# A change to a kernel

A Trainium2 kernel in raw Bass. Each change is traced through the code before it is run; then its result is given, and at the end why.

## The inputs

From the reference program:

~~~python
D_MODEL = 2048
BATCH = 1
SEQ = 256
DEPTH = 2
N_EVEN = (DEPTH + 1) // 2
N_ODD = DEPTH // 2
Q_BLOCK = 128
EPS = 1e-6
NEG_INF = -1e30
NSA_HEADS = 8
NSA_KV_HEADS = 2
NSA_GROUP = NSA_HEADS // NSA_KV_HEADS
NSA_HEAD_DIM = 128
CMP_LEN = 32
CMP_STRIDE = 16
CMP_HIDDEN = 256
SLC_LEN = 64
SLC_TOPN = 16
WINDOW = 512
MLA_HEADS = 8
MLA_Q_RANK = 512
MLA_KV_RANK = 512
MLA_NOPE = 128
MLA_ROPE = 64
MLA_V = 128
ROPE_THETA = 10000.0
FOX_HEADS = 16
FOX_HEAD_DIM = D_MODEL // FOX_HEADS
REL_BUCKETS = 32
REL_MAX_DIST = 4096
FFN_HIDDEN = ((8 * D_MODEL + 2) // 3 + 255) // 256 * 256
EVEN_SPLITS = (NSA_HEADS * NSA_HEAD_DIM, 3 * 2 * NSA_KV_HEADS * NSA_HEAD_DIM, 3 * NSA_HEADS,
               MLA_Q_RANK, MLA_KV_RANK, MLA_ROPE)
EVEN_IN = sum(EVEN_SPLITS)
EVEN_MIX = NSA_HEADS * NSA_HEAD_DIM + MLA_HEADS * MLA_V
FOX_SPLITS = (D_MODEL, D_MODEL, D_MODEL, FOX_HEADS, D_MODEL)
FOX_IN = sum(FOX_SPLITS)
kernel_name = 'hybrid_nsa_mla_fox_trunk'
~~~

The reference program's inputs, by name, type and shape:

~~~text
x: float32 [1, 256, 2048]
c: float32 [1, 2048]
positions: int32 [1, 256]
rel_bias: float32 [32, 8]
ada_w: float32 [2, 2048, 12288]
ada_b: float32 [2, 12288]
norm_mix: float32 [2, 2048]
norm_ffn: float32 [2, 2048]
ffn_w1: float32 [2, 2048, 5632]
ffn_w3: float32 [2, 2048, 5632]
ffn_w2: float32 [2, 5632, 2048]
even_w_in: float32 [1, 2048, 3672]
even_w_out: float32 [1, 2048, 2048]
nsa_gate_b: float32 [1, 24]
nsa_cmp_pos_k: float32 [1, 32, 128]
nsa_cmp_w1_k: float32 [1, 4096, 256]
nsa_cmp_w2_k: float32 [1, 256, 128]
nsa_cmp_pos_v: float32 [1, 32, 128]
nsa_cmp_w1_v: float32 [1, 4096, 256]
nsa_cmp_w2_v: float32 [1, 256, 128]
mla_q_norm: float32 [1, 512]
mla_w_uq: float32 [1, 512, 1536]
mla_kv_norm: float32 [1, 512]
mla_w_ukv: float32 [1, 512, 2048]
fox_w_in: float32 [1, 2048, 8208]
fox_w_out: float32 [1, 2048, 2048]
fox_f_b: float32 [1, 16]
fox_q_norm: float32 [1, 128]
fox_k_norm: float32 [1, 128]
final_norm: float32 [2048]
~~~

## The kernel

This version passes the check below. Parts that the changes do not touch are left out, as marked.

~~~python
from contextlib import ExitStack
import numpy as np
import concourse.bass as bass
import concourse.mybir as mybir
F32, F32R, BF16, I32 = mybir.dt.float32, mybir.dt.float32r, mybir.dt.bfloat16, mybir.dt.int32
ALU, ACT, AX = mybir.AluOpType, mybir.ActivationFunctionType, mybir.AxisListType
P, T, D, FF = 128, 256, 2048, 5632
KT = D // P
EPS, NEG = 1e-6, -1e30
RING = 4
SH1, SC1, G1, SH2, SC2, G2 = range(6)
GATES = ((0, G1), (0, G2), (1, G1), (1, G2))
GATE_OF = {"out0": 0, "down00": 1, "down01": 1, "down02": 1, "out1": 2, "down10": 3, "down11": 3, "down12": 3}
N_CMP, CMP_LEN, CMP_STRIDE = 15, 32, 16
NSA_SCALE, MLA_SCALE, FOX_SCALE = 128 ** -0.5, 192 ** -0.5, 128 ** -0.5
ADA_ORDER = [((layer, seg), kt) for layer, seg, a, b in (
    (0, G1, 0, 16), (0, SC2, 0, 16), (0, SH2, 0, 16), (0, G2, 0, 16),
    (1, SH1, 0, 8), (1, SC1, 0, 16), (1, SH1, 8, 16), (1, SC2, 0, 16), (1, G1, 0, 16), (1, SH2, 0, 16), (1, G2, 0, 16))
    for kt in range(a, b)]
ADA_DONE = {vec: n + 1 for n, (vec, kt) in enumerate(ADA_ORDER) if kt == KT - 1}
ADA_APART = (1, SH1)
ADA_BEFORE = dict(zip([v for v in ADA_DONE if v != ADA_APART][1:], [v for v in ADA_DONE if v != ADA_APART]))
BUCKET_FROM = [1, 2, 3, 4, 5, 6, 7, 8, 9, 10, 11, 12, 13, 14, 15, 16, 23, 32, 46, 64, 91, 128, 182, 256,
               363, 512, 725, 1024, 1449, 2048, 2897]
# ... lines 25 to 30 stand in the diff
S_PSG, S_PI, S_ALL = 256, 320, 322
def constants():
    c = np.zeros((P, C_ALL), np.float32)
    i = np.arange(P)
    c[:, C_ID:C_ID + P] = np.eye(P)
    c[:, C_UT:C_UT + P] = i[:, None] <= i[None, :]
    c[:, C_ONE:C_ONE + P] = 1.0
    c[:, C_NEG:C_NEG + P] = np.where(i[None, :] > i[:, None], NEG, 0.0)
    c[:, C_THR] = np.tile(np.array([NEG] + BUCKET_FROM, np.float32), 4)
    c[:, C_INV:C_INV + 32] = np.float32(10000.0) ** (-np.arange(32, dtype=np.float32) / np.float32(32))
    end = np.arange(N_CMP) * CMP_STRIDE + CMP_LEN - 1
    for tb in range(2):
        seen = end[None, :] <= (i + P * tb)[:, None]
        c[:, C_CM + 15 * tb:C_CM + 15 * tb + 15] = seen
        c[:, C_CN + 15 * tb:C_CN + 15 * tb + 15] = np.where(seen, 0.0, NEG)
# ... lines 46 to 59 left out
def spread_positions(pos):
    s = np.zeros((P, S_ALL), np.int32)
    s[:, 0:T] = pos[0]
    s[:, S_PSG:S_PI] = np.repeat(pos[0].reshape(64, 4).T, 32, axis=0)
    s[:, S_PI:] = pos[0].reshape(2, P).T
    return s
def tiled(w, starts, n, per=4):
    a = w.reshape(-1, per, P, w.shape[-1])
    return np.ascontiguousarray(np.stack([a[..., s:s + n].transpose(0, 2, 1, 3).reshape(-1, P, per * n) for s in starts]))
def laid_out(a):
    even, fox = a["even_w_in"][0], a["fox_w_in"][0]
    gates = np.concatenate([even[:, 2560:2584], even[:, 3608:3672]], axis=1)
# ... lines 72 to 86 stand in the diff
        self.src, self.nk, self.cols, self.kt0, self.vec, self.kt = src, nk, cols, kt0, vec, kt
        if kind == "a":
            self.vec, self.kt = ADA_ORDER[n]
class Chunk:
    def __init__(self, name, i, units, buf, before):
        self.name, self.i, self.units, self.buf, self.before = name, i, units, buf, before
        self.w = [u for u in units if u.kind == "w"]
# ... lines 94 to 97 left out
    def tick(self, ins, key, by=1):
        ins.then_inc(self.sem, by)
        self.value += by
        self.noted[key] = self.value
# ... lines 102 to 106 left out
class Plan:
# ... lines 108 to 111 left out
    def unit(self, kind, **kw):
        u = Unit(kind, self.s, {"w": self.w, "a": self.a, "r": self.r}[kind], self.w, self.a, self.r, **kw)
        self.s += 1
        self.w += kind == "w"
        self.a += kind == "a"
        self.r += kind == "r"
        self.kinds.append(kind)
        return u
    def chunk(self, name, i, weights, ada=0, buf=None, early=()):
        units, done = [], 0
        for j, (src, nk, cols, kt0) in enumerate(weights):
            units.append(early[j] if j < len(early) else self.unit("w", src=src, nk=nk, cols=cols, kt0=kt0))
            while done < ada * (j + 1) // len(weights):
                units.append(self.unit("a"))
                done += 1
        buf = i % 2 if buf is None else buf
        c = Chunk(name, i, units, buf, self.last[buf])
        self.last[buf] = c.key
        return c
class Up:
    def __init__(self, plan, layer, part, first, n, ada):
        self.vec = ADA_ORDER[plan.a][0] if ada else None
        assert not ada or ADA_ORDER[plan.a][1] == 0
        self.layer, self.first, self.n, self.ada = layer, first, n, ada
# ... lines 136 to 138 left out
        self.s0, self.w0, self.a0, self.before = plan.s, plan.w, plan.a, list(plan.last)
# ... lines 140 to 152 left out
        plan.last = [self.key + ("gate",), self.key + ("up",), None]
    def at(self, kind, j):
        return self.pattern.index((kind, j))
class Machine:
    def __init__(self, nc, t, ctx, known):
        self.nc, self.known, self.signals = nc, known, {}
        self.ctx = ctx
        def sb(name, shape, dt=F32):
            return ctx.enter_context(nc.sbuf_tensor(name, shape, dt))
        def overlay(*groups):
            size, made = 0, []
            for group in groups:
                with ExitStack() as one:
                    made.append([one.enter_context(nc.sbuf_tensor(n, s, d)) for n, s, d in group])
                size = max(size, sum(4 * int(np.prod(s[1:])) for _, s, _ in group))
            sb("room_" + groups[0][0][0], [P, size // 4])
            return made
        self.X = sb("X", [P, 2, D])
# ... lines 171 to 179 stand in the diff
            [("O", [P, 16, T], F32), ("KN", [P, 8, T], F32), ("RP", [P, 2, 8, 64], F32), ("KRO", [P, 2, P], F32),
             ("HCT", [P, 2, 2, 30], F32), ("KCT", [P, 32], F32), ("VCN", [P, 2, P], F32)])
        (self.GHI, self.GLO), (self.PRO,), (self.XT, self.CQH, self.CQL), (_, self.QN), (self.KT_F, self.V_F) = overlay(
            [("GHI", [P, KT, T], F32R), ("GLO", [P, KT, T], F32R)],
            [("PRO", [P, RING, 2048], F32)],
# ... lines 185 to 187 left out
        (self.BIAS, self.NV), (self.MV, self.QRK), (self.QT_F,), (self.WSH, self.WSL), (self.ACC2,) = overlay(
# ... lines 189 to 192 left out
            [("ACC2", [P, D], F32)])
        self.GROW = sb("GROW", [P, D])
# ... lines 195 to 199 left out
        (self.L, self.PT), (_, self.WTL) = overlay(
            [("L", [P, 2, 2, 384], F32), ("PT", [P, 2, 2, 384], F32)],
            [("WTL_ROOM", [P, 1024], F32), ("WTL", [P, 2048], F32R)])
        self.WTH = self.AHI[:, 8:16, :].rearrange("p k t -> p (k t)")
        self.CON = sb("CON", [P, C_ALL])
# ... lines 205 to 207 left out
        self.VC = sb("VC", [P, V_ALL])
        self.COND = sb("COND", [P, KT])
        self.GS = sb("GS", [P, 4, KT])
        self.SHM = sb("SHM", [P, 4, KT])
        self.MD = sb("MD", [P, KT])
# ... lines 213 to 232 left out
        self.ROWS = self.L[:, 1].rearrange("p a b -> p (a b)")[:, 0:512]
# ... lines 234 to 239 left out
        self.CZ = G[:, 1280:1280 + 34 * KT].rearrange("p (k z) -> p k z", z=34)
# ... lines 241 to 248 left out
        self.PS = ctx.enter_context(nc.psum_tensor("PS", [P, 8, 512], F32))
        self.ID, self.UT, self.ONE = (self.CON[:, c:c + P] for c in (C_ID, C_UT, C_ONE))
        self.pro_full = [ctx.enter_context(nc.semaphore(f"pro_full{i}")) for i in range(RING)]
        self.raw_full = [ctx.enter_context(nc.semaphore(f"raw_full{i}")) for i in range(RING)]
# ... lines 253 to 268 left out
    def acc(self, buf):
        return self.PS[:, 2 * buf:2 * buf + 2, :]
# ... lines 271 to 278 left out
    def adder(self, vec):
        return self.ACC2 if vec == ADA_APART else self.ACC
    def make_plan(self, t):
# ... lines 282 to 305 stand in the diff
            for src, nk, cols, kt0 in rows(t["cmp_in"][i], 256, per=8):
                self.cmp_in[i].append(plan.unit("r", src=src, nk=nk, cols=cols, kt0=kt0))
                self.nsa_ada.append(plan.unit("a"))
        self.mla_in = ([plan.chunk("mla", i, rows(t["mla_q"][i], 384), 1, buf=(i + 1) % 2) for i in range(4)]
                       + [plan.chunk("mla", 4 + i, rows(t["mla_kv"][i], 512), (2, 2, 1, 1)[i], buf=(i + 1) % 2) for i in range(4)])
        early, self.out_ada, self.out_order = [[], []], [], []
        for n, count in enumerate((1, 1, 1, 2, 1, 2, 1, 1)):
            src, nk, cols, kt0 = rows(t["even_out"][n % 2], 512)[n // 2]
            early[n % 2].append(plan.unit("w", src=src, nk=nk, cols=cols, kt0=kt0))
            self.out_ada.append([plan.unit("a") for _ in range(count)])
            self.out_order += [early[n % 2][-1]] + self.out_ada[-1]
        self.even_out = [plan.chunk("out0", i, rows(t["even_out"][i], 512), (0, 0, 4, 0)[i], early=early[i] if i < 2 else ()) for i in range(4)]
        def ffn(layer, ada_up, ada_down):
            parts = []
            for k, (first, n) in enumerate(((0, 4), (4, 4), (8, 3))):
# ... lines 321 to 329 left out
        self.fox_kind = [("q", 0), ("k", 0), ("f", 0), ("v", 0)] + [(kind, part) for part in (1, 2, 3) for kind in "qkv"]
        self.fox_at = {kp: s for s, kp in enumerate(self.fox_kind)}
        first = [[], []]
        for g in range(4):
            for s in range(2):
                src, nk, cols, kt0 = rows(t["fox_in"][4 * s], 512)[g]
                first[s].append(plan.unit("w", src=src, nk=nk, cols=cols, kt0=kt0))
        self.fox_in = []
        for s, (kind, part) in enumerate(self.fox_kind):
            weights = [(t["fox_f"], KT, 16, 0)] if kind == "f" else rows(t["fox_in"][4 * "qkv".index(kind) + part], 512)
            self.fox_in.append(plan.chunk("fox", s, weights, 1, buf=2 if kind == "f" else s % 2 if s < 2 else (s + 1) % 2, early=first[s] if s < 2 else ()))
        self.fox_first = sorted(self.fox_in[0].w + self.fox_in[1].w, key=lambda u: u.s)
        self.fox_g = [plan.chunk("fox_g", i, rows(t["fox_in"][12 + i], 512), (3, 2, 3, 2)[i], buf=i % 2) for i in range(4)]
        self.fox_out = [plan.chunk("out1", i, rows(t["fox_out"][i], 512), (3, 3, 3, 0)[i], buf=i % 2) for i in range(4)]
# ... lines 344 to 350 stand in the diff
                          ("out0", 3): (0, SH2), ("out1", 3): (1, SH2)}
        self.in_rows = {k: v for k, v in self.finish_at.items() if v[1] not in (G1, G2)}
        self.ahead = {1: self.ffns[0][0][0].first_units, 2: self.fox_first[:2], 3: self.ffns[1][0][0].first_units}
        self.first_unit = {units[0].n for units in self.ahead.values()}
        self.apart_free = {self.ahead[1][0].n: ("o_ready", 11), self.ahead[2][0].n: ("ada_sum", ((1, SH1), 3)),
# ... lines 356 to 360 left out
        self.norm_of = {"out0": 1, "down02": 2, "out1": 3, "down12": "final"}
        order = [("even_in", i) for i in range(7)]
        order += [("eo", 7)]
        for layer in range(2):
            order += [("norm", 2 * layer + 1, g) for g in range(4)]
            for k in range(3):
                order += [("up", layer, k), ("up", layer, k, "last")]
            if layer == 0:
# ... lines 369 to 374 stand in the diff
        name, i = key[0], key[1]
        if name == "even_in":
            return ("st_copied", key) if i < 3 else ("nv_ready", key) if i < 5 else ("st_ready", key) if i < 7 else ("gk_kept", key)
# ... lines 378 to 402 left out
    def w_view(self, tile, u):
# ... lines 404 to 407 left out
        return tile[:, (u.s if tile is self.RAW else u.n + (u.n in self.swapped)) % (RING if tile is self.RAW else 2), 0:u.nk * u.cols]
def flat(tile):
    return tile.rearrange("p a b -> p (a b)")
def sync_program(block, nc, t, out, m):
    @block.sync
    def _(sp):
        kinds = m.plan.kinds
        def load(u):
            if u.s >= RING:
                if kinds[u.s - RING] == "r":
                    sp.wait_ge(m["row_used"].sem, u.r_before - sum(k == "r" for k in kinds[u.s - RING + 1:u.s]))
                elif kinds[u.s - RING] == "w":
                    sp.wait_ge(m["lo_ready"].sem, u.w_before - sum(k == "w" for k in kinds[u.s - RING + 1:u.s]))
                else:
                    sp.wait_ge(m["ada_used"].sem, u.a_before - sum(k == "a" for k in kinds[u.s - RING + 1:u.s]))
# ... lines 423 to 431 stand in the diff
        def load_chunks(chunks):
            for c in chunks:
                for u in c.units:
                    load(u)
        def load_up(up):
            w1, w3 = t["ffn_1"][up.layer], t["ffn_3"][up.layer]
            layer, seg = up.vec or (0, 0)
            def turn(i, first):
                for j, (kind, n) in enumerate(up.pattern):
                    held, k = up.pattern[j - RING]
                    ago = j < RING
                    if first and ago:
                        sp.wait_ge(m["lo_ready"].sem, up.w0 - (RING - 1 - j))
                    elif held == "w":
                        sp.wait_ge(m["lo_ready"].sem, i * 8 + (up.w0 + k + 1 - 8 * ago))
                    else:
                        sp.wait_ge(m["ada_used"].sem, i * 4 + (up.a0 + k + 1 - 4 * ago))
                    slot = (up.s0 + j) % RING
                    if kind == "a":
                        at = slice(P * n, P * n + P) if first else bass.ds(i * (4 * P) + P * n, P)
                        sp.dma_start(m.RAW[:, slot, :], t["ada_w"][layer][at, D * seg:D * seg + D]).then_inc(m.raw_full[slot], 16)
                    else:
                        at = slice(P * up.first, P * up.first + P) if first else bass.ds(i * P + P * up.first, P)
                        of = m.first_turn[n] if first and up.peel else n
                        sp.dma_start(m.RAW[:, slot, :], (w1 if of < 4 else w3)[of % 4][at, :]).then_inc(m.raw_full[slot], 16)
            turn(0, True)
# ... lines 458 to 467 stand in the diff
        for n, u in enumerate(m.prologue):
            if isinstance(u, tuple):
# ... lines 470 to 472 left out
        load_chunks(m.even_in[3:])
        cmp_units = m.cmp_in[0] + m.cmp_in[1]
        for n, (u, a) in enumerate(zip(cmp_units, m.nsa_ada)):
            load(u)
            load(a)
            if n == 1:
                wait("ss_ready", ("even_in", 6))
                for i, name in enumerate(("nsa_cmp_w2_k", "nsa_cmp_w2_v")):
                    m["w2c_full"].tick(sp.dma_start(m.W2C[:, i], t[name][0].rearrange("(k p) n -> p k n", p=P)), "all", 16)
# ... lines 482 to 485 left out
        for up, down in m.ffns[0]:
# ... lines 487 to 492 left out
        for up, down in m.ffns[1]:
            load_up(up)
            load_chunks(down)
        for tb in range(2):
            for half, name in enumerate(("result", "result_act")):
                cols = slice(1024 * half, 1024 * half + 1024)
                sp.wait_ge(m[name].sem, m[name].at(tb))
                m["stored"].tick(sp.dma_start(out[0, P * tb:P * tb + P, cols], m.X[:, tb, cols]), "all", 16)
        sp.wait_ge(m["stored"].sem, m["stored"].at("all"))
def gpsimd_program(block, nc, t, out, m):
    @block.gpsimd
# ... lines 504 to 510 stand in the diff
                row = t["ada_b"][layer:layer + 1, D * seg + 512 * q:D * seg + 512 * q + 512]
                m["grow_bias"].tick(pool.dma_start(m.GSUM[32 * q:32 * q + 32, :], row.to_broadcast([32, 512])), k, 16)
# ... lines 513 to 517 left out
            m["gate_full"].tick(pool.dma_start(m.GROW[:], row.to_broadcast([P, D])), k, 16)
            wait("gate_full", k)
        pool.wait_ge(m["ada_sum"].sem, m["ada_sum"].at(((1, G2), 3)))
        m["gain_full"].tick(pool.dma_start(m.ACC[:], t["final_norm"].rearrange("(a n) -> a n", a=1).to_broadcast([P, D])), 0, 16)
        pool.wait_ge(m["gain_full"].sem, m["gain_full"].at(0))
def scalar_program(block, nc, t, out, m):
    @block.scalar
    def _(act):
        A = nc.scalar.activation
        def wait(name, key):
            act.wait_ge(m[name].sem, m[name].at(key))
        prepared = set()
        def hi(u):
            if u.s in prepared:
                return
            prepared.add(u.s)
            act.wait_ge(m.raw_full[u.s % RING], 16 * (u.s // RING + 1))
            if u.n in m.apart_free:
                wait(*m.apart_free[u.n])
            elif u.n >= 2 and u.n not in m.beside_ring:
                act.wait_ge(m["w_used"].sem, m.buffer_used(u))
            A(m.w_view(m.WHI, u), m.w_view(m.RAW, u), ACT.Copy).then_inc(m["hi_ready"].sem, 1)
# ... lines 540 to 590 left out
        def keep_x(n, i):
# ... lines 592 to 595 left out
            wait("gs_ready", n)
            for j in range(4):
                kt = 4 * i + j
                src = m.PS[:, 6:8, P * j:P * j + P] if i == 3 else m.tps(i % 2)[:, j, :].rearrange("p (b t) -> p b t", b=2)
                m["xg_kept"].tick(A(m.XG[:, kt, :].rearrange("p (b t) -> p b t", b=2), src, ACT.Copy, scale=m.GS[:, n, kt:kt + 1]), ("norm", n, i))
        def rows_summed(c, n, tb):
            wait("y_added", m.rows_key(c, tb))
# ... lines 603 to 607 left out
        def highs(n, g, tb=None):
# ... lines 609 to 612 left out
            for j in range(4):
                kt = 4 * g + j
# ... lines 615 to 629 left out
        m["con_full"].tick(act.dma_start(m.CON[:], t["const_table"][:, :]), 0, 16)
# ... lines 631 to 634 left out
        m["silu_done"].tick(A(m.COND[:], m.VC[:, V_C:V_C + KT], ACT.Silu), "cond")
        wait("x_full", "all")
        for i in range(4):
# ... lines 638 to 658 stand in the diff
                m["gates_ready"].tick(A(m.GATES[:], m.GATES[:], ACT.Sigmoid), 0)
                return
            chunk_done(c)
            if c.i < 5:
                wait(*(("bias_sum", 5) if c.i < 2 else ("t_done", ("even_in", 0 if c.i == 2 else c.i - 1))))
                m["st_copied"].tick(A(m.S2[:] if c.i == 1 else m.ST[:], m.acc(c.buf), ACT.Copy), c.key)
                if c.i >= 3:
                    m["nv_ready"].tick(A(m.NV[:, c.i - 3], m.acc(c.buf)[:, :, 256:512], ACT.Copy), c.key)
            else:
                squares(c.key, lambda tb: m.acc(c.buf)[:, tb, :], lambda tb: m.S2[:, tb, :])
# ... lines 669 to 700 left out
        wait("t_done", ("even_in", 6))
# ... lines 702 to 732 left out
        c0, c1, c2, c3 = (c.w for c in m.even_out)
# ... lines 734 to 789 left out
        def out_between(c, j):
            n = m.norm_of[c.key[0]]
            if c.i and j == 1:
                wait("y_added", (c.key[0], c.i - 1))
# ... lines 794 to 797 left out
        wait("y_added", ("out0", 0))
# ... lines 799 to 801 left out
        def ffn(parts, key, then, come, norm_in):
            for k, (up, down) in enumerate(parts):
# ... lines 804 to 807 left out
                def hi_at(i, j, apart=False):
                    s = up.at("w", j) if j < 8 else per
                    act.wait_ge(m.raw_full[(up.s0 + s) % RING], i * (16 * per // RING) + 16 * ((up.s0 + s) // RING + 1))
                    act.wait_ge(m["w_used"].sem, up.w0 if apart else i * 8 + (up.w0 + j - 1))
                    A(m.WHI[:, (up.w0 + j) % 2, :], m.RAW[:, (up.s0 + s) % RING, :], ACT.Copy).then_inc(m["hi_ready"].sem, 1)
                silu.loop(up.key + ("base",), up.n)
                def hidden(i, first):
# ... lines 815 to 831 left out
                    A(m.GHI[:, bass.ds(i * 4, 4), :], m.tps(0), ACT.Copy).then_inc(hs.sem, 1)
# ... lines 833 to 850 left out
                for c in down:
# ... lines 852 to 854 left out
                    if up.n == 3 and c.i:
                        wait("y_added", down[c.i - 1].key)
# ... lines 857 to 869 left out
        def fox_first(c):
# ... lines 871 to 878 left out
            kind, part = m.fox_kind[c.i]
# ... lines 880 to 937 left out
def tensor_program(block, nc, t, out, m):
    @block.tensor
    def _(pe):
        mm, turn = nc.tensor.matmul, nc.tensor.transpose
        def wait(name, key):
            pe.wait_ge(m[name].sem, m[name].at(key))
        def product(u_n, nk, cols, stat, dst, first, last, rows=(0, 1), between=None, at=2, apart=False):
            if apart:
                whi, wlo = (w.rearrange("p (k n) -> p k n", n=cols) for w in (m.WTH, m.WTL[:]))
            else:
                whi, wlo = (w[:, u_n % 2, 0:nk * cols].rearrange("p (k n) -> p k n", n=cols) for w in (m.WHI, m.WLO))
# ... lines 949 to 962 left out
        def turned_product(u, stat, dst, first, last):
            whi, wlo = (w[:, u.n % 2, 0:u.nk * u.cols].rearrange("p (k n) -> p k n", n=u.cols) for w in (m.WHI, m.WLO))
# ... lines 965 to 970 left out
        def unit(c, j, stat, ready, rows=(0, 1)):
            u = c.w[j]
            if j == 0 and c.before:
                wait(*m.freed_by(c.before))
            if ready:
                wait(*ready)
            pe.wait_ge(m["lo_ready"].sem, u.n + 1)
            if c.key in (("even_in", 7), ("fox", m.fox_at["f", 0])):
                turned_product(u, stat, m.acc(c.buf)[0:u.cols, 0, 0:T], j == 0, j == len(c.w) - 1).then_inc(m["w_used"].sem, 1)
                return
            ins = product(u.n, u.nk, u.cols, stat, lambda tb: m.acc(c.buf)[0:P if len(rows) == 2 else 30, tb, 0:u.cols],
                          j == 0, j == len(c.w) - 1, rows)
            ins.then_inc(m["w_used"].sem, 1)
# ... lines 984 to 1023 left out
        def x_turn(n, i):
            wait("y_added", ([k for k in m.norm_of if m.norm_of[k] == n][0], i))
# ... lines 1026 to 1033 left out
        def rows_turn(c, n, tb):
            wait("y_added", m.rows_key(c, tb))
# ... lines 1036 to 1048 left out
        def last_two(c, stat, ready):
            n, count = m.norm_of[c.key[0]], len(c.w)
# ... lines 1051 to 1065 left out
        def first_unit(c, n, u_n, dst, beside=None):
            whi, wlo = (w[:].rearrange("p (k n) -> p k n", n=512) for w in (m.WSH, m.WSL))
            for tb in range(2):
                for k in range(4):
                    wait("lo_split", ("norm", n, 0, tb, k))
                    xh, xl = (a[:, k, P * tb:P * tb + P] for a in (m.AHI, m.ALO))
                    mm(dst(tb), xh, whi[:, k, :], start=k == 0, stop=False)
                    mm(dst(tb), xh, wlo[:, k, :], start=False, stop=False)
                    ins = mm(dst(tb), xl, whi[:, k, :], start=False, stop=False)
                if tb == 0:
                    rows_turn(c, n, 1)
                    if n == 2:
                        finish((1, SC2), range(0, 8))
                        spread(n, 1)
                        finish((1, SC2), range(8, KT))
# ... lines 1081 to 1089 stand in the diff
            for k in ks:
                kt = u.kt0 + k
                wait("lo_split", ("norm", 0, kt))
                for tb in range(2):
                    xh, xl = (a[:, kt, P * tb:P * tb + P] for a in (m.AHI, m.ALO))
                    dst = m.acc(c.buf)[:, tb, :]
# ... lines 1096 to 1102 stand in the diff
                if c.key in m.finish_at:
                    if c.i == 3:
                        wait("xg_kept", ("norm", m.norm_of[c.key[0]], 1))
                    (vector_rows if c.key in m.in_rows else finish)(m.finish_at[c.key])
                out = c.key[0] in m.norm_of
                for j, u in enumerate(c.w):
# ... lines 1109 to 1114 left out
                    unit(c, j, stat(c, u), ready(c, j), rows)
                    if out and c.i and j == 0:
                        x_turn(m.norm_of[c.key[0]], c.i - 1)
                    if j == min(1, len(c.w) - 1) and i:
                        after(chunks[i - 1])
                    between(c, j)
# ... lines 1121 to 1127 stand in the diff
            for i in range(16):
                for a in range(3):
                    ins = mm(m.PS[:, 7, 32 * i:32 * i + 32], m.OH[q % 2][:, i, :], m.TBL[:, a].rearrange("p g h -> p (g h)"),
                             start=a == 0, stop=a == 2)
            m["bias_sum"].tick(ins, q)
# ... lines 1133 to 1141 left out
                    ins = turn(m.x_turned(g)[:, j, P * tb:P * tb + P], m.X[:, tb, at:at + P], m.ID)
            m["t_done"].tick(ins, ("norm", 0, g))
        def spread_both():
# ... lines 1145 to 1170 stand in the diff
        wait("cond_spaced", 0)
        mod_rows(0, 0)
        bias_piece(1)
        x_raw(0)
        x_raw(1)
        mod_rows(0, 1)
        spread_both()
# ... lines 1178 to 1204 stand in the diff
        def even_between(c, j):
            if c.i == 3 and j < 3:
                even_after(m.even_in[j])
        run(m.even_in[3:], lambda c, u: halves(m.AHI, m.ALO, u.kt0), lambda c, j: None, even_after, between=even_between)
        def cmp_unit(n):
            i, u = n // 4, m.cmp_in[n // 4][n % 4]
            pe.wait_ge(m.raw_full[u.s % RING], 16 * (u.s // RING + 1))
            for k in range(u.nk):
                g = 32 * (k % 4)
                ins = mm(m.PS[g:g + 32, 0, 256 * i:256 * i + 256], m.BF[:, i, u.kt0 + k, :], m.RAW[:, u.s % RING, 256 * k:256 * k + 256],
                         start=u.kt0 + k < 4, stop=u.kt0 + k >= 28)
# ... lines 1216 to 1261 left out
        wait(*m.freed_by(("even_in", 6)))
        scores(0)
        finish((0, G1))
        wait("gk_kept", ("even_in", 7))
        wait("tf_ready", ("even_in", 6))
# ... lines 1267 to 1271 left out
        wait("gates_in", ("even_in", 7))
# ... lines 1273 to 1380 left out
        def out_unit(i, j, half, within=lambda: None):
# ... lines 1382 to 1386 left out
            whi, wlo = (w[:, u.n % 2, :].rearrange("p (k n) -> p k n", n=512) for w in (m.WHI, m.WLO))
# ... lines 1388 to 1442 left out
        def ffn(parts, come, n_norm):
            for k, (up, down) in enumerate(parts):
# ... lines 1445 to 1451 left out
                def hidden(i, first):
                    for j in range(8):
                        buf, g = divmod(m.first_turn[j] if first else j, 4)
# ... lines 1455 to 1579 left out
        def fox_opening():
            q, k, f = m.fox_in[:3]
            for j, u in enumerate(m.fox_first):
# ... lines 1583 to 1593 left out
                product(u.n, 4, 512, halves(m.AHI, m.ALO, u.kt0), lambda tb: m.acc(c.buf)[:, tb, :], g == 0, g == 3).then_inc(m["w_used"].sem, 1)
# ... lines 1595 to 1599 left out
def vector_program(block, nc, t, out, m):
    @block.vector
    def _(dve):
        V = nc.vector
        TS, TT, STT = V.tensor_scalar, V.tensor_tensor, V.scalar_tensor_tensor
        def wait(name, key):
            dve.wait_ge(m[name].sem, m[name].at(key))
# ... lines 1607 to 1611 left out
        def lo(u):
            if u.s in prepared:
                return
            prepared.add(u.s)
            dve.wait_ge(m["hi_ready"].sem, u.n + 1)
            if u.n >= 2 and u.n not in m.apart_free and u.n not in m.beside_ring:
                dve.wait_ge(m["w_used"].sem, m.buffer_used(u))
            TT(m.w_view(m.WLO, u), m.w_view(m.RAW, u), m.w_view(m.WHI, u).bitcast(F32), ALU.subtract).then_inc(m["lo_ready"].sem, 1)
        def ada(u):
            v, kt, acc = u.vec, u.kt, m.adder(u.vec)
            dve.wait_ge(m.raw_full[u.s % RING], 16 * (u.s // RING + 1))
# ... lines 1623 to 1627 left out
            else:
                dve.wait_ge(m["ada_used"].sem, u.n)
                STT(out=acc[:], in0=raw, scalar=m.COND[:, kt:kt + 1], in1=acc[:], op0=ALU.mult, op1=ALU.add).then_inc(m["ada_used"].sem, 1)
        def finish(v):
            layer, seg = v
# ... lines 1633 to 1640 left out
        def modulate(layer, seg, n, total):
            bias = m.VC[:, V_ADA + 96 * layer + KT * seg:V_ADA + 96 * layer + KT * seg + KT]
# ... lines 1643 to 1647 left out
            else:
# ... lines 1649 to 1652 left out
                dve.wait_ge(m["gs_ready"].sem, m["gs_ready"].value)
# ... lines 1654 to 1710 left out
        for a, (src, rest) in enumerate(((m.DL, m.DL2), (m.DL2, m.DL3), (m.DL3, None))):
# ... lines 1712 to 1725 left out
        def angles():
# ... lines 1727 to 1731 left out
            for part in (6.28125, 0.0019350051879882812, 3.0199159819567e-07):
                link(STT(out=m.ANG[:, 0:2, :], in0=m.ANG[:, 2:4, :], scalar=-part, in1=m.ANG[:, 0:2, :], op0=ALU.mult, op1=ALU.add))
            link(TS(m.ANG[:, 0:2, :], m.ANG[:, 0:2, :], float(np.float32(3.1415925)), float(np.float32(-3.1415925)), ALU.min, ALU.max))
            link(STT(out=m.ANG[:, 2:4, :], in0=m.ANG[:, 0:2, :], scalar=-1.0, in1=m.ANG[:, 0:2, :], op0=ALU.mult, op1=ALU.min))
            m["ang_ready"].tick(TS(m.ANG[:, 2:4, :], m.ANG[:, 2:4, :], np.pi / 2, None, ALU.add), 0)
        def steps(q):
            tb, i0 = (0, 16 * q) if q < 2 else (1, 16 * (q - 2))
            if q >= 2:
                wait("bias_sum", q - 2)
            token = m.POST[:, P * tb:P * tb + P].unsqueeze(1).to_broadcast([P, 16, P])
            edge = m.PSG[:, i0:i0 + 16].unsqueeze(2).to_broadcast([P, 16, P])
            m["oh_ready"].tick(TT(m.OH[q % 2], token, edge, ALU.is_ge), q)
        def modulated(kt):
            if kt >= 4:
                wait("lo_split", ("norm", 0, kt - 4))
# ... lines 1747 to 1763 stand in the diff
        def rooted(g):
            wait("t_done", ("norm", 0, g))
            m["xg_ready"].tick(TT(m.XG[:, 4 * g:4 * g + 4, :], m.x_turned(g), m.RSP.unsqueeze(1).to_broadcast([P, 4, T]), ALU.mult), g)
        def keep_bias(q):
            tb, s0 = (0, 64 * q) if q < 2 else (1, 64 * (q - 2))
            wait("bias_sum", q)
            dst = m.BIAS[:, :, P * tb + s0:P * tb + s0 + 64].rearrange("p h s -> p s h")
            m["bias_kept"].tick(V.tensor_copy(dst, m.PS[:, 7, :].rearrange("p (s h) -> p s h", h=8)), q)
        steps(0)
        spaced()
        steps(1)
        keep_bias(0)
        steps(2)
        inverse_root(("norm", 0), 2, D)
        for tb in range(2):
            ins = TS(m.DG[:, tb, :], m.ID, m.RS[:, 3, tb:tb + 1], None, ALU.mult)
        m["diag_ready"].tick(ins, 0)
        keep_bias(1)
        wait("spread_done", 0)
# ... lines 1783 to 1809 stand in the diff
                m["gk_kept"].tick(V.tensor_copy(m.GK, m.acc(c.buf)[0:88, 0, 0:T]), c.key)
            elif c.i >= 5:
                inverse_root(c.key, 2, 512)
                wait("t_done", m.before_batch[c.key])
                for tb in range(2):
                    m["st_ready"].tick(TS(m.ST[:, tb, :], m.acc(c.buf)[:, tb, :], m.RS[:, 3, tb:tb + 1], None, ALU.mult), c.key)
        def bias_masked():
            dve.wait_ge(m["bias_kept"].sem, m["bias_kept"].value)
            after = m.CON[:, C_NEG:C_NEG + P].unsqueeze(1).to_broadcast([P, 8, P])
# ... lines 1819 to 1821 left out
        def blocks():
            link(V.memset(m.BF[:, :, :, 30:32], 0.0))
# ... lines 1824 to 1945 left out
        link(STT(out=lc, in0=m.PS[:, 4, 0:240], scalar=NSA_SCALE, in1=bc, op0=ALU.mult, op1=ALU.add))
# ... lines 1947 to 1984 left out
        c0, c1, c2, c3 = (c.w for c in m.even_out)
# ... lines 1986 to 2036 left out
        def residual(c):
            chunk_done(c)
            if c.key == ("out0", 1):
                wait("y_added", ("out0", 0))
# ... lines 2041 to 2086 left out
        def lows(n, g, tb=None):
            cols = slice(0, T) if tb is None else slice(P * tb, P * tb + P)
            for j in range(4):
                kt = 4 * g + j
# ... lines 2091 to 2119 left out
        def ffn(parts, then, come, norm_in):
            for k, (up, down) in enumerate(parts):
# ... lines 2122 to 2125 left out
                def clear(up):
                    if up.ada:
                        wait("ada_sum", (ADA_BEFORE[up.vec], 3))
                        link(V.memset(m.ACC[:], 0.0))
                per = len(up.pattern)
                def lo_at(i, s, j, apart=False):
                    dve.wait_ge(m["hi_ready"].sem, i * 8 + (up.w0 + j + 1))
                    dve.wait_ge(m["w_used"].sem, up.w0 if apart else i * 8 + (up.w0 + j - 1))
                    TT(m.WLO[:, (up.w0 + j) % 2, :], m.RAW[:, (up.s0 + s) % RING, :], m.WHI[:, (up.w0 + j) % 2, :].bitcast(F32), ALU.subtract).then_inc(m["lo_ready"].sem, 1)
                def hidden(i, first):
                    for s, (kind, j) in list(enumerate(up.pattern))[1:] + [(per, ("w", 8))]:
                        slot, full = (up.s0 + s) % RING, 16 * ((up.s0 + s) // RING + 1)
                        if kind == "a":
                            if first and j == 0:
                                clear(up)
                            dve.wait_ge(m.raw_full[slot], i * (16 * per // RING) + full)
# ... lines 2142 to 2217 left out
        def fox_first(c):
# ... lines 2219 to 2228 left out
            kind, part = m.fox_kind[c.i]
# ... lines 2230 to 2248 left out
        def fox_second(c):
            if c.key[0] == "fox_g":
                split_lo(c.key, m.GLO[:, 4 * c.i:4 * c.i + 4, :], m.tps(1), m.GHI[:, 4 * c.i:4 * c.i + 4, :])
            elif c.key[0] == "fox" and m.fox_kind[c.i][0] in "qk":
                kind, part = m.fox_kind[c.i]
# ... lines 2254 to 2332 left out
    for _ in range(2):
# ... lines 2334 to 2337 left out
~~~

## The check

Each version is built for the chip and then run in the instruction-level simulator with its race detector on. The run must end, and the outputs must be finite and agree with the reference within bounds. A version can fail by a data race, a semaphore race, a deadlock, NaN or inf, wrong values, a read of memory that it has not written, or a refusal by the build. The simulator fills memory that was never written with NaN and refuses most reads of bytes that still belong to an earlier tile.

## Change 1, to the kernel above

~~~diff
--- before.py
+++ after.py
@@ -25,6 +25,10 @@
 C_ID, C_UT, C_ONE, C_NEG, C_THR, C_INV, C_CM, C_CN = 0, 128, 256, 384, 512, 513, 545, 575
 C_BLK, C_LEAD, C_STACK, C_GROUP = 605, 609, 611, 643
 C_ALL = 647
+GROUPS = ((0, 3), (3, 4), (7, 4), (11, 3), (14, 2))
+LAST = len(GROUPS) - 1
+def row_tiles(n):
+    return 8 if n == 2 else 4
 V_C, V_MIX, V_FFN, V_QN, V_KVN, V_FQ, V_FK, V_PK = 0, 16, 48, 80, 84, 88, 89, 90
 V_PV, V_ADA, V_RB, V_RBS, V_GB, V_FB = 122, 154, 346, 354, 362, 386
 V_ALL = 387
@@ -72,15 +76,18 @@
     wide, quads = range(0, D, 512), range(0, FF, 512)
     def up(w):
         return np.stack([tiled(w[layer], quads, 512).transpose(1, 0, 2, 3).reshape(4, -1, 2048) for layer in range(2)])
+    opening = {}
+    for g, (at, n) in enumerate(GROUPS):
+        opening[f"ada_open{g}"] = np.stack([tiled(a["ada_w"][0], [D * seg + P * at], P * n, row_tiles(n))[0] for seg in (SH1, SC1)])
+        opening[f"even_open{g}"] = tiled(even[P * at:P * at + P * n], range(0, 1536, 512), 512, n)[:, 0]
     return {
-        "even_in": tiled(even, [512 * i + 24 * (i > 4) for i in range(7)], 512), "even_gates": tiled(gates, [0], 88, KT)[0, 0],
+        **opening, "even_in": tiled(even, [512 * i + 24 * (i > 4) for i in range(3, 7)], 512), "even_gates": tiled(gates, [0], 88, KT)[0, 0],
         "even_out": tiled(a["even_w_out"][0], wide, 512),
         "cmp_in": np.stack([tiled(a["nsa_cmp_w1_" + n][0], [0], 256, 8)[0] for n in "kv"]),
         "mla_q": tiled(a["mla_w_uq"][0], range(0, 1536, 384), 384), "mla_kv": tiled(a["mla_w_ukv"][0], range(0, 2048, 512), 512),
         "fox_in": tiled(fox, [*range(0, 3 * D, 512), *range(3 * D + 16, 4 * D + 16, 512)], 512), "fox_f": tiled(fox, [3 * D], 16, KT)[0, 0],
         "fox_out": tiled(a["fox_w_out"][0], wide, 512),
-        "ffn_1": up(a["ffn_w1"]), "ffn_3": up(a["ffn_w3"]), "ffn_2": np.stack([tiled(a["ffn_w2"][layer], wide, 512) for layer in range(2)]),
-        "ada_open": np.stack([tiled(a["ada_w"][0], range(D * seg, D * seg + D, 512), 512) for seg in (SH1, SC1)])}
+        "ffn_1": up(a["ffn_w1"]), "ffn_3": up(a["ffn_w3"]), "ffn_2": np.stack([tiled(a["ffn_w2"][layer], wide, 512) for layer in range(2)])}
 class Unit:
     def __init__(self, kind, s, n, w_before, a_before, r_before, src=None, nk=0, cols=0, kt0=0, vec=None, kt=0):
         self.kind, self.s, self.n, self.w_before, self.a_before, self.r_before = kind, s, n, w_before, a_before, r_before
@@ -171,9 +178,9 @@
         self.ACC = sb("ACC", [P, D])
         self.RAW = sb("RAW", [P, RING, 2048])
         self.WHI = sb("WHI", [P, 2, 2048], F32R)
-        (self.WLO,), (_, self.BF) = overlay(
+        (self.WLO,), (self.BF,) = overlay(
             [("WLO", [P, 2, 2048], F32R)],
-            [("BF_ROOM", [P, 2048], F32), ("BF", [P, 2, 32, 32], F32)])
+            [("BF", [P, 2, 32, 32], F32)])
         ((self.AHI, self.ALO), (_, self.XG), (self.O, self.KN, self.RP, self.KRO, self.HCT, self.KCT, self.VCN)) = overlay(
             [("AHI", [P, KT, T], F32R), ("ALO", [P, KT, T], F32R)],
             [("XG_ROOM", [P, KT, T], F32), ("XG", [P, KT, T], F32)],
@@ -282,24 +289,27 @@
         plan = self.plan = Plan()
         def rows(w, n, per=4):
             return [(w[k], per, n, per * k) for k in range(w.shape[0])]
-        self.prologue, self.scales = [], []
+        self.prologue, self.scales = [], [[] for _ in GROUPS]
         opening = [[], [], []]
         def scale_unit(g, i):
-            self.scales.append(plan.unit("r", vec=(0, SC1), kt=4 * i, kt0=512 * g))
-            self.prologue += [self.scales[-1], ("shift", g, i)]
+            n = GROUPS[g][1]
+            nk = row_tiles(n)
+            self.scales[g].append(plan.unit("r", src=t[f"ada_open{g}"][SC1, i], nk=nk, cols=P * n, kt=nk * i))
+            self.prologue += [self.scales[g][-1], ("shift", g, i)]
         def weight_unit(c, g):
-            src, nk, cols, kt0 = rows(t["even_in"][c], 512)[g]
-            opening[c].append(plan.unit("w", src=src, nk=nk, cols=cols, kt0=kt0))
+            at, n = GROUPS[g]
+            opening[c].append(plan.unit("w", src=t[f"even_open{g}"][c], nk=n, cols=512, kt0=at))
             self.prologue.append(opening[c][-1])
-        for g in range(4):
-            for i in range(3):
+        for g, (_, n) in enumerate(GROUPS):
+            count = KT // row_tiles(n)
+            for i in range(count - 1):
                 scale_unit(g, i)
             weight_unit(0, g)
-            scale_unit(g, 3)
+            scale_unit(g, count - 1)
             weight_unit(1, g)
             weight_unit(2, g)
-        self.even_in = [plan.chunk("even_in", i, rows(t["even_in"][i], 512), buf=i, early=opening[i]) for i in range(3)]
-        self.even_in += [plan.chunk("even_in", i, rows(t["even_in"][i], 512), 4, buf=(i + 1) % 2) for i in range(3, 7)]
+        self.even_in = [plan.chunk("even_in", i, [(u.src, u.nk, u.cols, u.kt0) for u in opening[i]], buf=i, early=opening[i]) for i in range(3)]
+        self.even_in += [plan.chunk("even_in", i, rows(t["even_in"][i - 3], 512), 4, buf=(i + 1) % 2) for i in range(3, 7)]
         self.even_in.append(plan.chunk("even_in", 7, [(t["even_gates"], KT, 88, 0)], buf=0))
         self.cmp_in, self.nsa_ada = [[], []], []
         for i in range(2):
@@ -344,7 +354,7 @@
         during = {("fox", 4): 0, ("fox", 5): 1, ("fox", 7): 2, ("fox", 8): 3, ("fox", 10): 4, ("fox", 11): 5, ("fox_g", 0): 6, ("fox_g", 1): 7}
         self.pair_in = {key: 12 + p for key, p in during.items()}
         self.ffns.append(ffn(1, (True, False, False), (none, none, none)))
-        assert plan.a == len(ADA_ORDER) and plan.r == KT + 8
+        assert plan.a == len(ADA_ORDER) and plan.r == sum(len(s) for s in self.scales) + 8
         self.pairs = [(n, h) for n in ("sel", "win", "mla") for h in (0, 2, 4, 6)] + [("fox", h) for h in range(0, 16, 2)]
         self.first_turn = [0, 4, 1, 5, 2, 6, 3, 7]
         self.finish_at = {("down00", 0): (0, G2), ("down01", 0): (1, SC1), ("down02", 0): (1, SH1), ("fox_g", 1): (1, G1), ("down10", 0): (1, G2),
@@ -369,6 +379,8 @@
                 order += [("norm", 2, g) for g in range(4)] + [("fox", s) for s, (kind, _) in enumerate(self.fox_kind) if kind in "qk"]
                 order += [("fox_g", i) for i in range(4)]
         self.before_batch = dict(zip(order[1:], order[:-1]))
+    def shift_at(self, g, i):
+        return sum(len(s) for s in self.scales[:g]) + i
     def buffer_used(self, u):
         return u.n - (3 if u.n - 1 in self.first_unit else 2 if u.n - 2 in self.first_unit or u.n in self.swapped else 1)
     def freed_by(self, key):
@@ -423,9 +435,6 @@
             slot, full = u.s % RING, m.raw_full[u.s % RING]
             if u.src is None:
                 (layer, seg), kt = u.vec, u.kt
-                if u.kind == "r":
-                    sp.dma_start(m.RAW[:, slot, :], t["ada_open"][seg, u.kt0 // 512, kt // 4]).then_inc(full, 16)
-                    return
                 sp.dma_start(m.RAW[:, slot, :], t["ada_w"][layer][P * kt:P * kt + P, D * seg:D * seg + D]).then_inc(full, 16)
                 return
             sp.dma_start(m.w_view(m.RAW, u), u.src).then_inc(full, 16)
@@ -458,10 +467,10 @@
             with sp.Fori(1, up.n) as i:
                 turn(i, False)
         def load_shift(g, i):
-            n = 4 * g + i
+            n, u = m.shift_at(g, i), m.scales[g][i]
             if n >= RING:
                 wait("shift_used", n - RING)
-            sp.dma_start(m.PRO[:, n % RING, :], t["ada_open"][SH1, g, i]).then_inc(m.pro_full[n % RING], 16)
+            sp.dma_start(m.PRO[:, n % RING, 0:u.nk * u.cols], t[f"ada_open{g}"][SH1, i]).then_inc(m.pro_full[n % RING], 16)
         def wait(name, key):
             sp.wait_ge(m[name].sem, m[name].at(key))
         m["vec_full"].tick(sp.dma_start(m.VC[:], t["vectors"][:, :]), 0, 16)
@@ -504,7 +513,7 @@
     def _(pool):
         def wait(name, key):
             pool.wait_ge(m[name].sem, m[name].at(key))
-        last_use = [("columns", 3), ("y_added", ("out0", 3)), ("y_added", ("down02", 3)), ("y_added", ("out1", 3))]
+        last_use = [("columns", LAST), ("y_added", ("out0", 3)), ("y_added", ("down02", 3)), ("y_added", ("out1", 3))]
         for k, (layer, seg) in enumerate(GATES):
             wait(*last_use[k])
             for q in range(4):
@@ -638,21 +647,23 @@
             x_squares(("norm", 0), i)
         root(("norm", 0), 2)
         def row_kept(g):
-            wait("shift_used", 4 * g + 3)
-            m["row_kept"].tick(A(m.ROWS, m.PS[:, 6, :], ACT.Copy), g)
+            n = P * GROUPS[g][1]
+            wait("shift_used", m.shift_at(g, len(m.scales[g]) - 1))
+            m["row_kept"].tick(A(m.ROWS[:, 0:n], m.PS[:, 6, 0:n], ACT.Copy), g)
         def opened(g):
             wait("gs_ready", ("open", g))
-            for kt in range(4 * g, 4 * g + 4):
+            at, n = GROUPS[g]
+            for kt in range(at, at + n):
                 m["hi_split"].tick(A(m.AHI[:, kt, :], m.XG[:, kt, :], ACT.Identity, scale=m.GS[:, 0, kt:kt + 1], bias=m.SHM[:, 0, kt:kt + 1]), ("norm", 0, kt))
         c0, c1, c2 = m.even_in[:3]
-        for g in range(4):
+        for g in range(LAST + 1):
             if g:
                 hi(c2.w[g - 1])
             hi(c0.w[g])
             row_kept(g)
             opened(g)
             hi(c1.w[g])
-        hi(c2.w[3])
+        hi(c2.w[LAST])
         def even_first(c):
             if c.i == 7:
                 wait("gates_in", c.key)
@@ -1081,9 +1092,10 @@
                     else:
                         beside(0)
             ins.then_inc(m["w_used"].sem, 1)
-        def opening_unit(c, j, ks=range(4)):
+        def opening_unit(c, j, ks=None):
             u = c.w[j]
-            whi, wlo = (w[:, u.n % 2, :].rearrange("p (k n) -> p k n", n=512) for w in (m.WHI, m.WLO))
+            ks = range(u.nk) if ks is None else ks
+            whi, wlo = (w[:, u.n % 2, 0:512 * u.nk].rearrange("p (k n) -> p k n", n=512) for w in (m.WHI, m.WLO))
             if j == 0 and c.i == 0:
                 wait("xg_ready", 3)
             pe.wait_ge(m["lo_ready"].sem, u.n + 1)
@@ -1096,7 +1108,7 @@
                     mm(dst, xh, whi[:, k, :], start=kt == 0, stop=False)
                     mm(dst, xh, wlo[:, k, :], start=False, stop=False)
                     ins = mm(dst, xl, whi[:, k, :], start=False, stop=kt == KT - 1)
-            if 3 in ks:
+            if u.nk - 1 in ks:
                 ins.then_inc(m["w_used"].sem, 1)
         def run(chunks, stat, ready, after=lambda c: None, rows=(0, 1), between=lambda c, j: None):
             for i, c in enumerate(chunks):
@@ -1121,7 +1133,7 @@
             after(chunks[-1])
         def bias_piece(q):
             wait("oh_ready", q)
-            if q == 4:
+            if q == 3:
                 wait("columns_read", 0)
             elif q:
                 wait("bias_kept", q - 1)
@@ -1145,26 +1157,27 @@
             wait("diag_ready", 0)
             m["spread_done"].tick(mm(m.PS[:, 5, 0:T], m.ONE, m.DGF, start=True, stop=True), 0)
         def cond_rows(k, src, odd, start, stop):
-            return mm(m.PS[32 * (k % 4):32 * (k % 4) + 32, 6, :], m.CZ[:, k, odd:odd + 32], src, start=start, stop=stop)
+            return mm(m.PS[32 * (k % 4):32 * (k % 4) + 32, 6, 0:src.shape[-1]], m.CZ[:, k, odd:odd + 32], src, start=start, stop=stop)
         def mod_rows(g, i):
-            u, n = m.scales[4 * g + i], 4 * g + i
+            u, n = m.scales[g][i], m.shift_at(g, i)
             pe.wait_ge(m.raw_full[u.s % RING], 16 * (u.s // RING + 1))
             if g and i == 0:
                 wait("row_kept", g - 1)
-            for k in range(4):
-                ins = cond_rows(u.kt + k, m.RAW[:, u.s % RING, 512 * k:512 * k + 512], 0, i == 0, False)
+            for k in range(u.nk):
+                ins = cond_rows(u.kt + k, m.RAW[:, u.s % RING, u.cols * k:u.cols * k + u.cols], 0, u.kt + k < 4, False)
             m["row_used"].tick(ins, ("ada", u.n))
             pe.wait_ge(m.pro_full[n % RING], 16 * (n // RING + 1))
-            for k in range(4):
-                ins = cond_rows(4 * i + k, m.PRO[:, n % RING, 512 * k:512 * k + 512], 1, False, i == 3)
+            for k in range(u.nk):
+                ins = cond_rows(u.kt + k, m.PRO[:, n % RING, u.cols * k:u.cols * k + u.cols], 1, False, u.kt + k >= KT - 4)
             m["shift_used"].tick(ins, n)
         def columns(g):
             wait("row_kept", g)
             if g < 2:
-                wait("bias_kept", (3, 5)[g])
+                wait("bias_kept", (2, 5)[g])
             both = m.PS[:, 7, 0:2 * KT].rearrange("p (s k) -> p s k", k=KT)
-            for j in range(4):
-                ins = mm(both[:, :, 4 * g + j], m.ROWS[:, P * j:P * j + P], m.CON[:, C_LEAD:C_LEAD + 2], start=True, stop=True)
+            at, n = GROUPS[g]
+            for j in range(n):
+                ins = mm(both[:, :, at + j], m.ROWS[:, P * j:P * j + P], m.CON[:, C_LEAD:C_LEAD + 2], start=True, stop=True)
             m["columns"].tick(ins, g)
         c0, c1, c2 = m.even_in[:3]
         bias_piece(0)
@@ -1178,27 +1191,38 @@
         bias_piece(2)
         mod_rows(0, 2)
         x_raw(2)
-        bias_piece(3)
         x_raw(3)
         mod_rows(0, 3)
         columns(0)
-        for g in range(1, 4):
+        for g in range(1, LAST):
+            four = GROUPS[g - 1][1] == 4
             opening_unit(c0, g - 1)
             mod_rows(g, 0)
             if g == 1:
-                bias_piece(4)
+                bias_piece(3)
             opening_unit(c1, g - 1, (0, 1))
             mod_rows(g, 1)
             if g == 1:
+                bias_piece(4)
+            opening_unit(c1, g - 1, (2, 3) if four else (2,))
+            mod_rows(g, 2)
+            if g == 1:
                 bias_piece(5)
-            opening_unit(c1, g - 1, (2, 3))
-            mod_rows(g, 2)
-            opening_unit(c2, g - 1, (0, 1))
+            if four:
+                opening_unit(c2, g - 1, (0,))
             mod_rows(g, 3)
+            opening_unit(c2, g - 1, (1,) if four else (0,))
             columns(g)
-            opening_unit(c2, g - 1, (2, 3))
+            opening_unit(c2, g - 1, (2, 3) if four else (1, 2))
+        opening_unit(c0, LAST - 1)
+        mod_rows(LAST, 0)
+        opening_unit(c1, LAST - 1)
+        mod_rows(LAST, 1)
+        opening_unit(c2, LAST - 1, (0,))
+        columns(LAST)
+        opening_unit(c2, LAST - 1, (1, 2))
         for c in (c0, c1, c2):
-            opening_unit(c, 3)
+            opening_unit(c, LAST)
         def even_after(c):
             if c.i < 7:
                 staged(c.key, (0, P) if c.i in (3, 4) else range(0, 512, P), int(c.i < 3), m.S2 if c.i == 1 else m.ST)
@@ -1747,17 +1771,18 @@
             m["tf_ready"].tick(TS(m.TF[:, kt % 4, :], m.XG[:, kt, :], m.GS[:, 0, kt:kt + 1], m.SHM[:, 0, kt:kt + 1], ALU.mult, ALU.add), ("norm", 0, kt))
         def opened(g):
             wait("columns", g)
-            at = slice(4 * g, 4 * g + 4)
+            kt0, n = GROUPS[g]
+            at = slice(kt0, kt0 + n)
             bias = m.VC[:, V_ADA:V_ADA + 6 * KT].rearrange("p (s k) -> p s k", k=KT)[:, :, at]
-            TT(m.SHM[:, 0, at], m.PS[:, 7, KT + 4 * g:KT + 4 * g + 4], bias[:, SH1], ALU.add)
+            TT(m.SHM[:, 0, at], m.PS[:, 7, KT + kt0:KT + kt0 + n], bias[:, SH1], ALU.add)
             m["columns_read"].tick(TT(m.MD[:, at], m.PS[:, 7, at], bias[:, SC1], ALU.add), g)
             dve.wait_ge(m["columns_read"].sem, m["columns_read"].value)
-            m["gs_ready"].tick(STT(out=m.GS[:, 0, at], in0=m.MD[:, at], scalar=1.0, in1=m.VC[:, V_MIX + 4 * g:V_MIX + 4 * g + 4],
+            m["gs_ready"].tick(STT(out=m.GS[:, 0, at], in0=m.MD[:, at], scalar=1.0, in1=m.VC[:, V_MIX + kt0:V_MIX + kt0 + n],
                                    op0=ALU.add, op1=ALU.mult), ("open", g))
             dve.wait_ge(m["gs_ready"].sem, m["gs_ready"].value)
-            modulated(4 * g)
-            for kt in range(4 * g, 4 * g + 4):
-                if kt % 4 < 3:
+            modulated(kt0)
+            for kt in range(kt0, kt0 + n):
+                if kt + 1 < kt0 + n:
                     modulated(kt + 1)
                 wait("tf_ready", ("norm", 0, kt))
                 split_lo(("norm", 0, kt), m.ALO[:, kt, :], m.TF[:, kt % 4, :], m.AHI[:, kt, :])
@@ -1783,27 +1808,28 @@
         link(V.tensor_copy(m.RSP, m.PS[:, 5, 0:T]))
         rooted(0)
         rooted(1)
+        c0, c1, c2 = m.even_in[:3]
         keep_bias(2)
-        steps(3)
+        lo(c0.w[0])
         rooted(2)
-        keep_bias(3)
         rooted(3)
-        c0, c1, c2 = m.even_in[:3]
-        lo(c0.w[0])
         opened(0)
         lo(c1.w[0])
-        for g in range(1, 4):
+        for g in range(1, LAST + 1):
             if g == 1:
+                steps(3)
+            lo(c2.w[g - 1])
+            if g == 1:
+                keep_bias(3)
                 steps(4)
                 steps(5)
                 keep_bias(4)
-            lo(c2.w[g - 1])
+            lo(c0.w[g])
             if g == 1:
                 keep_bias(5)
-            lo(c0.w[g])
             opened(g)
             lo(c1.w[g])
-        lo(c2.w[3])
+        lo(c2.w[LAST])
         def even_first(c):
             if c.i == 7:
                 chunk_done(c)
~~~

### Trace

1. Hunks in order.
- Constants: `GROUPS` (3, 4, 4, 3, 2 tiles), `LAST` = 4, `row_tiles`.
- Host layout: `ada_open{g}`, `even_open{g}`; `even_in` keeps sections 3 to 6.
- `BF` moves from the second half of WLO to the first.
- Plan: `scales` nested per group, r units get `src`, 15 opening w units, new r assert, `shift_at`.
- SP: special r load removed, `load_shift` resized.
- Pool: first `last_use` is ("columns", LAST).
- ACT: `row_kept`, `opened` and the `hi` order per group.
- PE: `opening_unit`, `bias_piece`, `cond_rows`, `mod_rows`, `columns` (banks 6, 7) and the prologue schedule.
- DVE: `opened` slices; order of `steps`, `keep_bias`, `lo`.

2. Shapes. `tiled(..., P * n, row_tiles(n))[0]` gives [KT/per, P, per*P*n]: 4 blocks of 1536 (n=3), 4 of 2048 (n=4), 2 of 2048 (n=2, per=8). `[SC1, i]` indexes the stack of (SH1, SC1), SC1 = 1: right. `even_open` reshapes P*n rows to one block, so `[:, 0]` is [3, P, 512n]; `[c]` is [P, 512n]. `w_view(m.RAW, u)` takes `0:u.nk*u.cols` = 1536, 2048 or 1024, never over 2048. The three sections start at 0, 512, 1024, as before. `t["even_in"][i - 3]` matches the shortened list. r units: 4+4+4+4+2 = 18, plus 8 for `cmp_in`: the assert holds.

3. Do r units still load? `src` is now set, so `if u.src is None` is skipped and the general line `sp.dma_start(m.w_view(m.RAW, u), u.src)` fills the slot and increments `raw_full`. The earlier part of `w_view` is left out; w and cmp r units already reach RAW by that call.

4. PSUM accumulation in bank 6. `cond_rows` writes quadrant `k % 4`, columns 0 to n*128. Start is now `u.kt + k < 4`. For nk=8, i=0, tiles 0 to 3 start the four quadrants, 4 to 7 accumulate; i=1 gives tiles 8 to 15. The Trainium skill's PSUM page says the first-matmul flag clears the bank across written quadrants, so four starts in four quadrants do not disturb each other. Shift rows follow with start False over the same columns; CZ takes the true tile index. `row_kept` reads exactly `0:n` over all four quadrants: everything it reads was written.

5. Ring order, could SP and PE lock? Group 0 has s = r0,r1,r2,w0,r3,w1,w2 = 0..6; groups 1 to 3 start at 7, 14, 21; group 4 is r0 28, w0 29, r1 30, w1 31, w2 32.
- g=1: s=7 needs slot 3, freed by lo(c0.w[0]), now before `rooted(2)`; its hi has n=0 and no w_used wait. s=9 needs lo(c1.w[0]), after `opened(0)`, whose `columns(0)` needs only group 0. s=10 needs lo(c2.w[0]), waiting w_used >= 1, given by opening_unit(c0, 0), before mod_rows(1, 0).
- Middle, g=2: s=16 needs lo(c1.w[1]) (w_used >= 3, from c2's closing piece); s=17 needs lo(c2.w[1]) (w_used >= 4, from c0 unit 1); mod_rows(2, 3) reads s=18 behind it. All givers precede.
- Last: s=28 needs lo(c0.w[3]); s=30 needs lo(c1.w[3]); row_kept(4) follows hi(c0.w[4]), n=12, w_used >= 11, given by opening_unit(c1, 3) before mod_rows(4, 1). No cycle.

6. PRO: n = shift_at(g, i) runs 0..17, `shift_used` n-4 before refill, `pro_full` 16*(n//4+1). Only one DMA is in flight per slot.

7. Does every unit increment w_used once? `u.nk - 1 in ks`. Unit 0 (nk 3): c1 (0,1),(2,); c2 (0,),(1,2). Units 1, 2 (nk 4): c1 (0,1),(2,3); c2 (0,),(1,),(2,3). Unit 3 (nk 3): c2 (0,),(1,2). Unit 4 whole. One increment each, all k covered once. n = 3g+c, the order of hi and lo. Start at kt 0 and stop at kt 15 still fall once per chunk.

8. Bias pieces in bank 7. DVE: keep_bias(2), ..., opened(0), lo(c1.w[0]), steps(3), lo(c2.w[0]), keep_bias(3), steps(4), steps(5), keep_bias(4), lo(c0.w[1]), keep_bias(5), opened(1). PE: pieces 0 to 2, columns(0) after bias_kept 2, c0, mod(1,0), piece 3 after columns_read 0 and oh_ready 3, c1, mod(1,1), piece 4 after bias_kept 3, c1's rest, mod(1,2), piece 5 after bias_kept 4, columns(1) after bias_kept 5.
- Is lo(c0.w[1]) before keep_bias(5) a lock? It needs hi with w_used >= 2, from c1's `(2,)` piece, which precedes piece 5; raw s=10 is loaded by step 5. No.
- steps(4) overwrites OH[0] after bias_sum 2; steps(5) overwrites OH[1] after bias_sum 3, and steps(3) after bias_sum 1. Covered. OH's own placement is left out.

9. Can columns(g+1) write bank 7 while DVE reads columns(g)? It waits `row_kept` g+1; ACT issues that after `opened(g)`, which waits gs_ready ("open", g), behind both PSUM reads on DVE. The same chain protects ROWS from overwrite under PE's read. Closed, for g=4 too. Bank 6: mod_rows(g, 0) waits row_kept g-1 before its first matmul.

10. DVE `opened`: slices kt0..kt0+n of MD, SHM, GS, and V_MIX + kt0 agree in width. TF slot kt % 4: modulated(3) opens group 1 into slot 3, first use; modulated(4) waits lo_split 0; modulated(14) waits lo_split 10. `modulated(kt + 1)` stops inside the group, so GS is ready.

11. BF. Opening w units went from 12 to 15, so parity flips: the gates unit was n = 12+16 = 28 (slot 0), now 15+16 = 31 (slot 1). BF, exactly 2048 floats, was slot 1, now slot 0: again opposite the gates unit and on the slot of n = 30, the last even_in 6 unit. The first mla unit was 29 (slot 1), now 32 (slot 0): mirrored. Visible products all use `u.n % 2` or `(up.w0 + j) % 2`. Guards before `blocks()` and the `swapped` definition are left out.

12. Later ring: s shifts by 5. `load_up` uses `(up.s0 + s) % RING` with counts from the same sums, so the offset cancels. Pool's first wait moves to the real last `columns`, after all CZ reads.

13. No fault is found in printed lines. The riskiest access is BF in WLO slot 0 against the weight units, closed by the 28-to-31 parity count; next the bank 7 sharing, closed by `if q == 3: wait("columns_read", 0)` and `(2, 5)[g]`. The residue is an unseen place tied to the old slot parity. The forecast is a pass.

Verdict before the run: it passes the check (chance of passing: 83 in 100).

### Result

The version passed the check. It also gave the right result on a Trainium2 chip.

## Why change 1 passed

A near version failed with a data race:

~~~text
RaceCondition: Single-core race (core 0)
WRITE(BF) without proper synchronization with prior op READ(WLO) which is PE instruction #1211, but this WRITE is only synchronized with PE instructions through #1209.
Prior Instruction I-4755 :  PE Matmult out=[dt.float32@PS_set:[[4096, 88], [1, 256]]] in=[dt.float32r@AHI_set:[[4096, 128], [1, 256]], dt.float32r@WLO_set+2048:[[4096, 128], [1, 88]]] start_tensor_calc=False stop_tensor_calc=False tile_size=(128, 128) tile_position=(0, 0) 
Current Instruction I-13368 : DVE Memset out=[dt.float32@BF_set+30:[[2048, 128], [32, 64], [1, 2]]] mode=Const constant=0  update:S[dve_step]++1
~~~

From that version to this one:

~~~diff
--- before.py
+++ after.py
@@ -179,7 +179,7 @@
         self.RAW = sb("RAW", [P, RING, 2048])
         self.WHI = sb("WHI", [P, 2, 2048], F32R)
-        (self.WLO,), (_, self.BF) = overlay(
+        (self.WLO,), (self.BF,) = overlay(
             [("WLO", [P, 2, 2048], F32R)],
-            [("BF_ROOM", [P, 2048], F32), ("BF", [P, 2, 32, 32], F32)])
+            [("BF", [P, 2, 32, 32], F32)])
         ((self.AHI, self.ALO), (_, self.XG), (self.O, self.KN, self.RP, self.KRO, self.HCT, self.KCT, self.VCN)) = overlay(
             [("AHI", [P, KT, T], F32R), ("ALO", [P, KT, T], F32R)],
~~~

The place most easily broken is `BF`, laid over `WLO` by `overlay`. The opening now has 15 weight units instead of 12, so every later unit's parity flips. Chunks 3 to 6 of `even_in` take n = 15 to 30, and the gates unit is n = 31. `turned_product` reads `w[:, u.n % 2, 0:u.nk * u.cols]`, so its low weights lie in slot 1, from float 2048. At the parent they were n = 28, slot 0, with `BF` in slot 1.

The near version kept `BF_ROOM` and thus `BF` at float 2048. Its message names the pair: Matmult I-4755 reads `WLO_set+2048` with 88 columns, the width of the gates chunk, and the DVE Memset I-13368 writes `BF_set+30`, which is `link(V.memset(m.BF[:, :, :, 30:32], 0.0))`. That Memset is ordered after PE instructions only through #1209, while the read is #1211.

`(self.BF,)` with no room tensor puts `BF` at float 0, in slot 0. The gates read then does not overlap it. Slot 0 last held n = 30, as slot 1 last held n = 27 before. The rule comes from the message (an overlapping write must be ordered after the read) and the slot arithmetic from the code. The waits before the Memset are left out. The version also ran right on the chip.

The trace in hindsight. The forecast was right. Step 11 decided it: n = 31 falls in slot 1 and `BF` in slot 0, and the near version's message confirms it by the read at `WLO_set+2048`. One statement there is false: "Visible products all use `u.n % 2` or `(up.w0 + j) % 2`". `product` with `apart` uses `m.WTH` and `m.WTL`, `first_unit` uses `m.WSH` and `m.WSL`, and `(up.w0 + j) % 2` stands in the ACT and DVE splits. The verdict does not rest on it. Step 12 also misquotes `load_up`: its line is `slot = (up.s0 + j) % RING`, while `(up.s0 + s) % RING` stands in the ACT and DVE splits; both start from `up.s0`, so the conclusion stands. The counts in steps 2, 5, 6, 7, 8 and 10 hold on recount. Step 11 also left the guards before `blocks()` and `swapped` open, since those lines are left out; the pass settles both for this version in the simulator, and the chip run gave right values.

To carry over. When a change alters how many units pass before a tensor laid over one half of a two-slot buffer, recompute the slot parity of the last reader and move the overlay if the parity flips.
